# A change to a kernel

A Trainium2 kernel in raw Bass. Each change is traced through the code before it is run; then its result is given, and at the end why.

## The inputs

From the reference program:

~~~python
D_MODEL = 2048
BATCH = 1
SEQ = 512
DEPTH = 1
CHUNK = 64
D_MIX = D_MODEL
ATTN_WIDTH = D_MIX // 2
SSD_WIDTH = D_MIX - ATTN_WIDTH
ATTN_HEAD_DIM = 128
ATTN_Q_HEADS = ATTN_WIDTH // ATTN_HEAD_DIM
ATTN_KV_HEADS = 2
ROPE_THETA = 500000.0
ROPE_PARTIAL_DIV = 4
IDX_HEADS = 16
IDX_HEAD_DIM = 64
IDX_TOPK_MAX = 256
Q_BLOCK = 128
SSD_HEAD_DIM = 64
SSD_HEADS = SSD_WIDTH // SSD_HEAD_DIM
SSD_GROUPS = 4
SSD_HEADS_PER_GROUP = SSD_HEADS // SSD_GROUPS
SSD_STATE = 128
SSD_CONV = 4
SSD_CHUNK = CHUNK
SSD_XBC_WIDTH = SSD_WIDTH + 2 * SSD_GROUPS * SSD_STATE
DEEPNORM_ALPHA = (2.0 * DEPTH) ** 0.25
DEEPNORM_BETA = (8.0 * DEPTH) ** -0.25
LN_EPS = 1e-5
RMS_EPS = 1e-5
IN_WIDTHS = (
    ATTN_Q_HEADS * ATTN_HEAD_DIM,
    ATTN_KV_HEADS * ATTN_HEAD_DIM,
    ATTN_KV_HEADS * ATTN_HEAD_DIM,
    ATTN_WIDTH,
    IDX_HEADS * IDX_HEAD_DIM,
    IDX_HEAD_DIM,
    IDX_HEADS,
    SSD_WIDTH,
    SSD_XBC_WIDTH,
    SSD_HEADS,
)
IN_TOTAL = sum(IN_WIDTHS)
VALUE_COL = 2
def setup_inputs(seed=0):
    out = dict(first_inputs(seed))
    for name, value in second_inputs(seed + 1).items():
        if name != "x":
            out[name + "_2"] = value
    return out
def setup_inputs(seed=0):
    import zlib
    import numpy as np
    out = dict(_drawn_inputs(seed))
    spreads = {}
    factors = {'conv_b': 7.585,
     'ln_b': 3.834,
     'norm1_g_2': 5.291,
     'gm_norm_g_2': 8.0,
     'gm_bs_2': 4.269,
     'q_norm_g_2': 8.0,
     'k_norm_g_2': 8.0,
     'out_norm_g_2': 6.091,
     'norm2_g_2': 4.954,
     'b_group_2': 8.0,
     'b_route_2': 8.0}
    for name, (base, spread) in spreads.items():
        noise = np.random.default_rng([zlib.crc32(name.encode()), seed]).standard_normal(out[name].shape)
        drawn = base * np.exp(spread * noise) if base else spread * noise
        out[name] = __import__('jax').numpy.asarray(drawn.astype(out[name].dtype))
    for name, factor in factors.items():
        out[name] = (out[name] * factor).astype(out[name].dtype)
    return out
~~~

## The kernel

This version passes the check below. Parts that the changes do not touch are left out, as marked.

~~~python
import concourse.bass as bass
from concourse import mybir
from contextlib import ExitStack
import numpy as np
F32 = mybir.dt.float32
I32 = mybir.dt.int32
ALU = mybir.AluOpType
ACT = mybir.ActivationFunctionType
AX = mybir.AxisListType
P = 128
S = 512
D = 2048
TT = S // P
KD = D // P
BLK = 64
NE, NG, EPG, DE = 32, 4, 8, 256
NBLK = 48
# ... lines 18 to 26 left out
def host_constants():
# ... lines 28 to 30 left out
    def rope(rot, theta=500000.0):
        half = rot // 2
# ... lines 33 to 54 left out
    at, cols, out = 0, {}, []
    for name, a in parts.items():
        a = np.ascontiguousarray(a).astype(np.float32)
        cols[name] = (at, at + a.shape[1])
# ... lines 59 to 61 left out
CONST, COLS = host_constants()
class Steps:
    def __init__(self, eng, own):
        self.eng, self.own, self.n, self.last, self.counts = eng, own, 0, None, {}
    def do(self, ins, sem=None, value=None):
        if sem is None:
            self.n += 1
            ins.then_inc(self.own, 1)
            self.last = (self.own, self.n)
        else:
            if value is None:
                value = self.counts[sem.name] = self.counts.get(sem.name, 0) + 1
            ins.then_inc(sem, 1)
            self.last = (sem, value)
    def settle(self):
        self.eng.wait_ge(*self.last)
def program(nc, a, out):
    ctx = ExitStack()
    with ctx:
        def sb(name, shape, dt=F32):
            return ctx.enter_context(nc.sbuf_tensor(name, shape, dt))
        sems = {}
        def sem(name):
            if name not in sems:
                sems[name] = ctx.enter_context(nc.semaphore(name))
            return sems[name]
        RX = sb("RX", [P, 8192])
        RH = sb("RH", [P, 8192])
        RM = sb("RM", [P, 8192])
        RW = sb("RW", [P, 8192])
        RA = sb("RA", [P, 10240])
        RG = sb("RG", [P, 6144])
        cst = sb("cst", [P, CONST.shape[1]])
        C = {k: cst[:, i:j] for k, (i, j) in COLS.items()}
        ident = C["ident"]
        ps = [ctx.enter_context(nc.psum_tensor(f"bank{i}", [P, 512], F32)) for i in range(8)]
        X = RX[:, :].rearrange("p (k t) -> p k t", k=KD)
        H = RH[:, :].rearrange("p (t d) -> p t d", t=TT)
# ... lines 100 to 102 left out
        macc = RG[:, 0:2048]
# ... lines 104 to 108 left out
        SL = RA[:, 2048:4096].rearrange("p (s t) -> p s t", s=4)
# ... lines 110 to 118 left out
        Z = RM[:, 0:4096].rearrange("p (t e) -> p t e", t=TT)
# ... lines 120 to 126 left out
        Pb = [x.rearrange("p (h n) -> p h n", h=4) for x in (RA[:, 4608:6656], RX[:, 2048:4096])]
        T = RA[:, 4608:6656].rearrange("p (t n) -> p t n", t=TT)
        PT = [x.rearrange("p (k n) -> p k n", k=4) for x in (RA[:, 6656:8704], RX[:, 4096:6144])]
        RT = RA[:, 6656:7680].rearrange("p (s n) -> p s n", s=2)
        TK = RA[:, 8704:9216].rearrange("p (t n) -> p t n", t=TT)
        lng = RA[:, 0:2048]
        lnb = RA[:, 2048:4096]
# ... lines 134 to 139 stand in the diff
        V2 = RA[:, 6144:8192].rearrange("p (t e) -> p t e", t=TT)
        SQ = RA[:, 8192:10240].rearrange("p (t e) -> p t e", t=TT)
        qT2 = RM[:, 0:2048].rearrange("p (h t) -> p h t", h=4)
        kT2 = RM[:, 2048:4096].rearrange("p (h t) -> p h t", h=4)
        Y = RM[:, 4096:8192].rearrange("p (t e) -> p t e", t=TT)
        yT = RX[:, 0:4096].rearrange("p (k t) -> p k t", k=8)
        off = [0, 512, 896, 1152]
        TRI = 1280
        SPall, ATall, EAall = ([RX[:, b + TRI * w:b + TRI * (w + 1)] for w in range(2)] for b in (0, 2 * TRI, 4 * TRI))
        def tri(part, j):
# ... lines 150 to 166 stand in the diff
        dtb = sb("dtb", [P, 16])
        alog = sb("alog", [P, 16])
# ... lines 169 to 193 left out
        MV = sb("MV", [P, 6, KD])
        bmod = sb("bmod", [P, 6, KD])
        lmod = sb("lmod", [P, 6, KD])
        n1g = sb("n1g", [P, KD])
        n2g = sb("n2g", [P, KD])
        G1 = sb("G1", [P, KD])
        G2 = sb("G2", [P, KD])
        bst = RA[:, 6144:6240].rearrange("p (t c s) -> p t c s", t=TT, c=4)
        mv = sb("mv", [P, TT, 2])
        gmg = RG[:, 2048:2560]
        WS = RG[:, 2560:3072].rearrange("p (g t) -> p g t", g=4)
        WR = RG[:, 3072:3648].rearrange("p (k e) -> p k e", k=KD)
# ... lines 206 to 223 left out
        nbk = sb("nbk", [P, NE])
        bend = sb("bend", [P, NE])
# ... lines 226 to 240 stand in the diff
        chunks += [("small", w_in, None, 96, 16, True)]
        chunks += [("z", w_in, C_Z + 512 * i, 512, 16, True) for i in range(2)]
# ... lines 243 to 254 left out
        for c, ch in enumerate(chunks):
            for q in range(ch[4] // 4):
# ... lines 257 to 259 left out
                loads.append((c, q))
# ... lines 261 to 286 left out
        for kt in range(KD):
# ... lines 288 to 342 left out
        def filled(eng, key):
            b, n = use[key]
            eng.wait_ge(bank_full[b], n + 1)
            return ps[b]
# ... lines 347 to 351 left out
        def barrier(eng, me, who=("pe", "act", "dve")):
            eng.sem_inc(phase[me], 1)
# ... lines 354 to 361 left out
        mod_landed = [sem("mod_landed0"), sem("mod_landed1")]
        mod_used = sem("mod_used")
# ... lines 364 to 370 stand in the diff
            return row.partition_broadcast(P)
        @block.sync
        def _(sp):
            ws = a["conv_w"][0].rearrange("t (j p) -> (t j) p", p=P)
            SMALL.append((cst[:, :], a["const"]))
            SMALL.append((ccol[:, :], a["c_2"].rearrange("b (p k) -> (b p) k", k=KD)))
            SMALL.append((packrow[0:64, :], ws))
            SMALL.append((packrow[64:80, :], a["conv_b"].rearrange("l (j p) -> (l j) p", p=P)))
            SMALL.append((packrow[80:88, :], a["ssd_norm_w"].rearrange("l (j p) -> (l j) p", p=P)))
            SMALL.append((packrow[88:96, :], a["out_norm_g_2"].rearrange("l (j p) -> (l j) p", p=P)))
            SMALL.append((packrow[96:97, :], a["q_norm_g_2"]))
            SMALL.append((packrow[97:98, :], a["k_norm_g_2"]))
            SMALL.append((packrow[98:102, :], a["gm_bs_2"][0]))
# ... lines 384 to 393 stand in the diff
            n = 0
            for c, q in loads:
# ... lines 396 to 408 left out
                if n == 4:
                    for dst, src in SMALL[1:]:
                        sp.dma_start(dst, src).then_inc(small_landed, 16)
            sp.wait_ge(sem("routed"), 1)
# ... lines 413 to 420 stand in the diff
                    for u in range(2):
                        e = sp.value_load(blki[0:1, bass.ds(i * 2 + u, 1)], min_val=0, max_val=NE - 1)
                        sp.wait_ge(sem(f"up_done{u}"), i + 1)
                        sp.dma_start(WGt[u], wgv[e]).then_inc(sem(f"wg_landed{u}"), 16)
                        sp.dma_start(WUt[u], wuv[e]).then_inc(sem(f"wu_landed{u}"), 16)
                        sp.wait_ge(sem(f"down_done{u}"), i + 1)
                        sp.dma_start(WDt[u], wdv[e]).then_inc(sem(f"wd_landed{u}"), 16)
        @block.gpsimd
        def _(pool):
            st = Steps(pool, sem("pool_done"))
            st.do(nc.gpsimd.memset(zidx[:, :], 0))
            st.settle()
            pool.dma_start(slot_d.rearrange("(p n) o -> p (n o)", p=P), zidx[:, :]).then_inc(sem("idx_cleared"), 16)
            wm = a["w_mod_2"].rearrange("(p k) n -> p k n", k=KD)
            for s in range(6 * KD):
                v, kt = divmod(s, KD)
                if s == 40:
                    for me in ("pe", "act", "dve"):
                        pool.wait_ge(phase[me], 1)
                    pool.wait_ge(small_landed, 16 * N_SMALL)
# ... lines 441 to 457 left out
                if s == 75:
                    for me in ("pe", "act", "dve"):
                        pool.wait_ge(phase[me], 3)
                    st.do(nc.gpsimd.memset(RX[:, 0:D], 0.0))
                    st.settle()
                    spare = ys_d[16 * BLK:, :].rearrange("(n p) d -> p n d", p=P)
                    pool.dma_start(spare, RX[:, 0:D].unsqueeze(1).to_broadcast([P, (NBLK - 16) * BLK // P, D])).then_inc(sem("ys_cleared"), 16)
                pool.dma_start(mring[:, s % 2, :], wm[:, kt, v * D:(v + 1) * D]).then_inc(mod_landed[s % 2], 16)
            pool.wait_ge(sem("routed"), 1)
            pool.wait_ge(sem("idx_cleared"), 16)
# ... lines 468 to 486 stand in the diff
                with pool.If(i * 2 < blocks):
                    gather(i * 2 + 1, 1, i)
# ... lines 489 to 491 left out
            for tt in range(TT):
                if tt >= 2:
                    pool.wait_ge(sem("picked_used"), tt - 1)
                for k in range(2):
                    pool.indirect_dma_start(out=picked[tt % 2][k], out_offset=None, in_=ys_d,
                                            in_offset=bass.IndirectOffsetOnAxis(ap=sli[:, k, tt:tt + 1], axis=0)).then_inc(sem(f"picked_landed{tt % 2}"), 16)
        @block.tensor
        def _(pe):
            def claim(key):
# ... lines 501 to 503 left out
                return ps[b]
# ... lines 505 to 511 left out
            def transposes(key, srcs):
                bk = claim(key)
                for n, src in enumerate(srcs):
                    ins = nc.tensor.transpose(bk[0:src.shape[1], n * P:n * P + src.shape[0]], src, ident[0:src.shape[0], 0:src.shape[0]])
                full(ins, key)
            def project(c):
# ... lines 518 to 520 left out
                for kt in range(kk):
# ... lines 522 to 524 left out
                    for j in range(4):
                        key = ("P", c, j)
                        if kt == 0:
                            banks.append(claim(key))
# ... lines 529 to 534 left out
                        if kt == kk - 1:
                            full(ins, key)
                            if j == 3:
                                pe.wait_ge(*last[0])
                                pe.sem_inc(slot_free, 1)
                        elif kt % 4 == 3 and j == 3:
                            ins.then_inc(slot_free, 1)
            def mod_sum(v):
# ... lines 543 to 549 stand in the diff
                i = c - first[kind]
                for key in posts(c):
                    j = key[2]
                    if kind == "xbc":
                        pe.wait_ge(sem("silu_done"), 4 * i + j + 1)
                        src = SL[:, j, :] if i < 2 else bfm[:, j, :]
                        transposes(key, [src[:, tt * P:(tt + 1) * P] for tt in range(TT)])
# ... lines 557 to 565 left out
            def index_scores():
                pe.wait_ge(sem("index_turned"), 1)
                for hd, i in IX:
                    bk = claim(("IX", i, hd))
                    lo, nk = 64 * (hd % 2), (i + 1) * P
                    full(nc.tensor.matmul(bk[:, 0:nk], qiT[lo:lo + 64, hd // 2, i * P:nk], kiT[lo:lo + 64, 0:nk], start=True, stop=True),
# ... lines 572 to 577 left out
                full(nc.tensor.matmul(bk[:, 64:128], C["ones"], flat, start=True, stop=True), "cum")
# ... lines 579 to 595 left out
            pe.wait_ge(small_landed, 16 * N_SMALL)
# ... lines 597 to 606 left out
                nc.tensor.matmul(bk[:, :], C["before"], neg_ident.unsqueeze(1).to_broadcast([P, SR, P]), start=True, stop=True)
# ... lines 608 to 660 left out
            bar()
            pe.wait_ge(sem("xn_ready"), 2)
# ... lines 663 to 669 stand in the diff
            bar()
            for tt in range(TT):
# ... lines 672 to 680 left out
            def log_a(h):
                pe.wait_ge(sem("fail_ready"), h + 1)
                for j in range(4):
                    bk = ps[use["Z", h, j][0]]
                    n = S - P * j
                    for jj in range(j, 4):
                        nc.tensor.matmul(bk[:, (jj - j) * P:n], C["neg_from"] if jj == j else C["neg_ones"], tri(SPall[h % 2], jj),
                                         start=False, stop=False, skip_group_check=True)
                    ins = nc.tensor.matmul(bk[:, 0:P], ident, C["not_before"], start=False, stop=True, skip_group_check=True)
# ... lines 690 to 713 left out
            stage(4)
            bar()
# ... lines 716 to 722 stand in the diff
            for tt in range(TT):
                for kt in range(KD):
                    ins = nc.tensor.matmul(bk[:, tt * 36:(tt + 1) * 36], X[:, kt, tt * P:(tt + 1) * P], WR[:, kt, :], start=kt == 0, stop=kt == KD - 1)
# ... lines 726 to 728 left out
            for tt in range(TT):
                for s in range(tt + 1):
                    nc.tensor.matmul(bk[:, tt * NE:(tt + 1) * NE], C["before"] if s == tt else C["ones"], EM[:, s, :], start=s == 0, stop=s == tt)
            for s in range(TT):
                ins = nc.tensor.matmul(bk[:, P:P + NE], C["ones"], EM[:, s, :], start=s == 0, stop=s == TT - 1)
# ... lines 734 to 736 left out
            blocks = pe.value_load(nbi[0:1, 0:1], min_val=1, max_val=NBLK)
            for name in ("up_done", "down_done", "t_done"):
                for u in range(2):
                    pe.sem_inc(sem(f"{name}{u}"), 1)
            def turn(block, w, before):
                pe.wait_ge(sem(f"xg_landed{w}"), before * 16 + 16)
# ... lines 743 to 771 stand in the diff
        def _(act):
            st = Steps(act, sem("act_done"))
            def fn(dst, src, func, s=None, v=None, **kw):
                st.do(nc.scalar.activation(dst, src, func, **kw), s, v)
# ... lines 776 to 780 left out
            act.wait_ge(small_landed, 16 * N_SMALL)
            fn(csil[:, :], ccol[:, :], ACT.Silu, sem("csil_ready"))
            for kt in range(1, KD, 2):
                bk = filled(act, ("xT", kt))
                fn(X[:, kt, :], bk[:, :], ACT.Copy, *freed(("xT", kt)))
            st.settle()
            act.sem_inc(xT_act, 8)
            def take_post(c):
                kind = chunks[c][0]
                i = c - first[kind]
                for key in posts(c):
                    j = key[2]
                    bk = filled(act, key)
                    if kind == "xbc":
                        src = bk[:, :].rearrange("p (t e) -> p t e", t=TT)
                        dst = xs[:, :, (4 * i + j) * P:(4 * i + j + 1) * P] if i < 2 else btm[:, :, j * P:(j + 1) * P]
# ... lines 797 to 809 left out
            def work(c):
                kind = chunks[c][0]
                i = c - first[kind]
                for j in range(4):
                    key = ("P", c, j)
                    if kind == "xbc":
                        act.wait_ge(sem("conv_done"), 4 * i + j + 1)
                        dst = SL[:, j, :] if i < 2 else (bfm if i == 2 else cfm)[:, j, :]
                        fn(dst, CV[:, j % 2, :], ACT.Silu, sem("silu_done"))
# ... lines 819 to 837 left out
                    elif kind == "out2":
# ... lines 839 to 841 left out
                        act.sem_inc(sem("part_squared"), 1)
                    elif kind == "v2":
                        fn(V2[:, j, :], filled(act, key)[:, :], ACT.Copy, *freed(key))
                if kind in ("small", "q", "kv", "qi", "va", "q2", "k2"):
                    st.settle()
                    act.sem_inc(sem("copied"), 1)
# ... lines 848 to 850 left out
            def stage(n):
                for c in STAGES[n]:
                    if c > STAGES[n][0]:
                        take_post(c - 1)
                    if c == IX_AT:
                        st.settle()
                        act.sem_inc(sem("index_turned"), 1)
# ... lines 858 to 879 left out
            def decays(i):
# ... lines 881 to 889 left out
                act.sem_inc(sem("diff_exp"), 1)
            def squares(i):
# ... lines 892 to 895 left out
                act.sem_inc(sem("ms_summed"), 1)
# ... lines 897 to 909 left out
            def exps(k):
# ... lines 911 to 917 left out
                act.sem_inc(sem("exp_done"), 1)
            exps(0)
            for k, (i, g) in enumerate(GROUPS):
# ... lines 921 to 924 left out
                for kb in range(i + 1):
                    key = ("PT", i, g, kb)
                    fn(PT[k % 2][:, kb, :], filled(act, key)[:, :], ACT.Copy, *freed(key))
                    st.settle()
                    act.sem_inc(sem("pt_ready"), 1)
# ... lines 930 to 932 left out
            act.dma_start(lng, bcast_row(a["ln_g"][0])).then_inc(sem("ln_landed"), 16)
            act.dma_start(lnb, bcast_row(a["ln_b"][0])).then_inc(sem("ln_landed"), 16)
# ... lines 935 to 942 stand in the diff
            def norm_hidden(n):
                act.wait_ge(sem("msq_ready"), n + 1)
                fn(rs[:, 0:4], rs[:, 0:4], ACT.Sqrt, sem("msq_root"))
                st.settle()
                for tt in range(TT // 2, TT):
                    fn(XN[:, tt, :], H[:, tt, :], ACT.Copy, sem("xn_ready_act"), scale=rs[:, tt:tt + 1])
# ... lines 949 to 955 left out
            act.sem_inc(sem("squares_done"), 1)
            norm_hidden(0)
            for kt in range(1, KD, 2):
                key = ("hT", kt)
                fn(X[:, kt, :], filled(act, key)[:, :], ACT.Identity, *freed(key), scale=G1[:, kt:kt + 1], bias=MV[:, 0, kt:kt + 1])
# ... lines 961 to 967 left out
            for pair in (0, 2):
# ... lines 969 to 972 left out
                for h in (pair, pair + 1):
                    if h >= 2:
                        filled(act, ("O", h - 2))
                    for j in range(4):
                        act.wait_ge(sem("log_a_ready"), 4 * h + j + 1)
                        fn(tri(ATall[h % 2], j), ps[use["Z", h, j][0]][:, 0:S - P * j], ACT.Exp, *freed(("Z", h, j)))
                    st.settle()
                    act.sem_inc(sem("a_ready"), 1)
            act.wait_ge(sem("mean_ready"), 4)
            fn(rs[:, 0:32], rs[:, 0:32], ACT.Sqrt, sem("root_ready"))
            for ct in range(8):
                key = ("yT", ct)
                fn(yT[:, ct, :], filled(act, key)[:, :], ACT.Copy, *freed(key), scale=pack[:, 88 + ct:89 + ct])
            bar()
            act.wait_ge(sem("mod_out"), 6)
            for n, v in enumerate((2, 5)):
# ... lines 989 to 995 stand in the diff
            for kt in range(1, KD, 2):
                key = ("h2T", kt)
                fn(X[:, kt, :], filled(act, key)[:, :], ACT.Identity, *freed(key), scale=G2[:, kt:kt + 1], bias=MV[:, 3, kt:kt + 1])
            st.settle()
            act.sem_inc(sem("h2T_act"), 8)
            act.dma_start(xn2_d.rearrange("(t p) d -> p t d", p=P), XN).then_inc(sem("xn_stored"), 16)
# ... lines 1002 to 1006 left out
            bar()
            act.wait_ge(sem("routed"), 1)
# ... lines 1009 to 1025 stand in the diff
            for tt in range(TT):
                act.wait_ge(sem("out_ready"), tt + 1)
                act.dma_start(out[0, tt * P:(tt + 1) * P, :], H[:, tt, :]).then_inc(sem("out_stored"), 16)
            act.wait_ge(sem("out_stored"), 16 * TT)
        @block.vector
        def _(dve):
# ... lines 1032 to 1036 left out
            def tt_(dst, x, y, op, s=None, n=None):
                st.do(v.tensor_tensor(dst, x, y, op), s, n)
            def ts(dst, x, s1, s2, op0, op1=None, s=None, n=None):
                if op1 is None:
                    st.do(v.tensor_scalar(dst, x, s1, None, op0), s, n)
                else:
                    st.do(v.tensor_scalar(dst, x, s1, s2, op0, op1), s, n)
            def stt(dst, x, sc, y, op0, op1, s=None, n=None):
                st.do(v.scalar_tensor_tensor(out=dst, in0=x, scalar=sc, in1=y, op0=op0, op1=op1), s, n)
            def per(x, shape):
                return x.unsqueeze(len(x.shape)).to_broadcast(shape)
            mod_step = [0]
            def mod_steps(n):
                for _ in range(n):
                    s = mod_step[0]
                    vec, kt = divmod(s, KD)
# ... lines 1053 to 1061 left out
                    if kt == KD - 1:
                        st.settle()
                        dve.sem_inc(mod_ready, 1)
            def mod_take(vec):
# ... lines 1066 to 1069 left out
                tt_(MV[:, vec, :], MV[:, vec, :], lmod[:, vec, :], ALU.add, sem("mod_out"))
# ... lines 1071 to 1087 left out
            def index_sums():
                for m, (hd, i) in enumerate(IX):
# ... lines 1090 to 1095 left out
                    if hd == 0:
                        ts(BIAS[i], r, w, None, ALU.mult, s=sem("relu_used"))
# ... lines 1098 to 1124 left out
            dve.wait_ge(small_landed, 16 * N_SMALL)
# ... lines 1126 to 1128 left out
            dve.sem_inc(xT_dve, 8)
# ... lines 1130 to 1151 left out
            def work(c):
                kind = chunks[c][0]
                i = c - first[kind]
                if kind == "xbc":
                    for j in range(4):
# ... lines 1157 to 1168 left out
                        dve.sem_inc(sem("conv_done"), 1)
                elif kind == "small":
# ... lines 1171 to 1176 left out
                    dve.sem_inc(sem("ki_ready"), 1)
                elif kind in ("q", "kv", "qi"):
# ... lines 1179 to 1185 left out
                    dve.sem_inc(sem("rope_ready"), 1)
                elif kind == "out":
                    if i == 0:
                        dve.wait_ge(x_landed, 32 * TT)
                    for tt in range(TT):
                        key = ("P", c, tt)
                        part = H[:, tt, i * 512:(i + 1) * 512]
                        stt(part, part, ALPHA, filled(dve, key)[:, :], ALU.mult, ALU.add, *freed(key))
                        st.settle()
                        st.do(v.bn_stats(bst[:, tt, i, :], part))
                elif kind in ("va", "q2", "k2"):
# ... lines 1197 to 1208 left out
                    tt_(x, x, per(rs[:, 0:16], [P, 16, P]), ALU.mult)
                    st.settle()
                    if kind == "va":
                        tt_(VA, VA, gmg[:, :].unsqueeze(1).to_broadcast([P, TT, 512]), ALU.mult)
                    else:
# ... lines 1214 to 1220 stand in the diff
                        st.settle()
                        part = H[:, tt, i * 512:(i + 1) * 512]
                        tt_(part, part, gtmp, ALU.add, sem("part_ready"))
# ... lines 1224 to 1243 left out
            def middle(i):
# ... lines 1245 to 1248 left out
                dve.sem_inc(sem("decay_ready"), 1)
            def back(i):
                c, g = divmod(i, SG)
                cols = slice(g * 256, (g + 1) * 256)
# ... lines 1253 to 1266 left out
                if i < 12:
# ... lines 1268 to 1276 left out
                    dve.sem_inc(sem("state_ready"), 1)
# ... lines 1278 to 1285 left out
            for i in range(16):
                c, g = divmod(i, SG)
                z = Z[:, c, g * 256:(g + 1) * 256]
                ts(z, z, rs[:, i:i + 1], None, ALU.mult, s=sem("gated_ready"))
# ... lines 1290 to 1292 left out
            def logits(k):
# ... lines 1294 to 1304 left out
                ts(nm[:, k % 2, :], mx[:, k % 2, :], -1.0, None, ALU.mult, s=sem("max_ready"))
            def normalise(k):
# ... lines 1307 to 1311 left out
                tt_(p, p, per(rc[:, k % 2, :], [P, 4, nk]), ALU.mult, sem("probs_ready"))
# ... lines 1313 to 1346 left out
            def norm_hidden(n):
                inv_mean(rs[:, 0:4], ss[:, 0:4], D, 1e-6, sem("msq_ready"))
                dve.wait_ge(sem("msq_root"), n + 1)
                for tt in range(TT // 2):
                    ts(XN[:, tt, :], H[:, tt, :], rs[:, tt:tt + 1], None, ALU.mult, s=sem("xn_ready"))
# ... lines 1352 to 1362 left out
            for tt in range(TT):
                key = ("SPG", tt)
                bk = filled(dve, key)
                for g in range(4):
                    cols = slice(g * P, (g + 1) * P)
                    stt(Y[:, tt, cols], bk[:, cols], pack[:, 98 + g:99 + g], UA[:, tt, cols], ALU.add, ALU.mult,
                        *(freed(key) if g == 3 else (None, None)))
            def negative_abs(h):
# ... lines 1371 to 1380 left out
                dve.sem_inc(sem("abs_ready"), 1)
            def softplus(h):
# ... lines 1383 to 1385 left out
                for j in range(4):
                    part = tri(SPall[h % 2], j)[:, 0:P]
                    tt_(part, part, C["before"], ALU.mult)
                st.settle()
                dve.sem_inc(sem("fail_ready"), 1)
# ... lines 1391 to 1411 left out
            tt_(x, x, per(rs[:, 0:32], [P, 32, P]), ALU.mult, sem("y_ready"))
# ... lines 1413 to 1427 left out
            dve.sem_inc(sem("h2T_dve"), 8)
# ... lines 1429 to 1435 left out
            tt_(oh[:, :, :], gl, per(gm1[:, :], [P, TT, 4]), ALU.is_equal, sem("group_in"))
# ... lines 1437 to 1483 left out
            tt_(cnt, per(nbk[:, :], [P, NE, 8]), C["thresholds"].unsqueeze(1).to_broadcast([P, NE, 8]), ALU.is_gt)
# ... lines 1485 to 1487 left out
            st.do(v.tensor_tensor_scan(bend[:, :], C["ones"][:, 0:NE], nbk[:, :], 0.0, ALU.mult, ALU.add))
# ... lines 1489 to 1491 left out
            stt(slot[:, :, :], nbk[:, :].unsqueeze(1).to_broadcast([P, TT, NE]), float(BLK), bk[:, 0:P].rearrange("p (t e) -> p t e", t=TT),
                ALU.mult, ALU.add, *freed("rank"))
            st.settle()
            for k, E in enumerate((E1, E2)):
                tt_(E[:, :, :], E[:, :, :], slot[:, :, :], ALU.mult)
                st.settle()
# ... lines 1498 to 1504 stand in the diff
            st.do(v.tensor_reduce(blke[:, :], wide, AX.X, ALU.add))
            st.settle()
            ts(blke[:, :], blke[:, :], NE - 1.0, None, ALU.min)
            st.settle()
            st.do(v.tensor_copy(blki[:, :], blke[:, :]))
            st.do(v.tensor_copy(nbi[:, :], bend[0:1, NE - 1:NE]))
            st.settle()
# ... lines 1512 to 1542 stand in the diff
                y0, y1 = picked[tt % 2]
                dve.wait_ge(sem(f"picked_landed{tt % 2}"), 32 * (tt // 2 + 1))
# ... lines 1545 to 1549 left out
                dve.sem_inc(sem("picked_used"), 1)
_INS = ["x", "w_in", "w_out", "conv_w", "conv_b", "dt_bias", "a_log", "d_skip", "ssd_norm_w", "ln_g", "ln_b", "c_2",
        "w_mod_2", "b_mod_2", "mod_layer_2", "norm1_g_2", "w_in_2", "gm_norm_g_2", "gm_ws_2", "gm_bs_2", "q_norm_g_2",
        "k_norm_g_2", "out_norm_g_2", "w_out_2", "norm2_g_2", "w_group_2", "b_group_2", "w_route_2", "b_route_2",
        "w_gate_2", "w_up_2", "w_down_2"]
def kernel(**inputs):
# ... lines 1556 to 1559 left out
    for name in _INS:
        arr = np.ascontiguousarray(inputs[name])
        arrays[f"in_{name}"] = arr
        args[name] = nc.dram_tensor(f"in_{name}", arr.shape, mybir.dt.from_np(arr.dtype), kind="ExternalInput").ap()
# ... lines 1564 to 1569 left out
~~~

## The check

Each version is built for the chip and then run in the instruction-level simulator with its race detector on. The run must end, and the outputs must be finite and agree with the reference within bounds. A version can fail by a data race, a semaphore race, a deadlock, NaN or inf, wrong values, a read of memory that it has not written, or a refusal by the build. The simulator fills memory that was never written with NaN and refuses most reads of bytes that still belong to an earlier tile. The race detector takes semaphore waits and drains, with what follows from them, as order. Queue order serves between TensorE's matmuls and transposes, except in the row-tile case below; on another engine it does not order a compute instruction's write after an earlier compute instruction's read, whatever the distance. It also counts as data races, when nothing orders them, two engines on one PSUM bank and 32-partition quadrant, reads included; two matmuls from different row tiles of one tiling mode into one bank and quadrant; and two Pool instructions in which different Q7 cores both read or both write the same 16 partitions, the cores being counted from each operand's start partition. A wait on an engine's compute instruction covers its earlier compute instructions. Most reads of SBUF or PSUM bytes last written under another tensor's name are refused, padding included.

## Change 1, to the kernel above

~~~diff
--- before.py
+++ after.py
@@ -134,6 +134,7 @@
         junk = RA[:, 4096:6144]
         XN = RM[:, :].rearrange("p (t d) -> p t d", t=TT)
         XNx = RM[:, :].rearrange("p (t q k) -> p t k q", t=TT, k=KD)
+        XNh = RM[:, :].rearrange("p (t h q j) -> p t h j q", t=TT, h=2, j=8)
         VA = RA[:, 0:2048].rearrange("p (t e) -> p t e", t=TT)
         UA = RA[:, 2048:4096].rearrange("p (t e) -> p t e", t=TT)
         T2 = RA[:, 4096:6144].rearrange("p (t e) -> p t e", t=TT)
@@ -150,17 +151,18 @@
             return part[:, off[j]:off[j] + S - P * j]
         YSQ = RX[:, 4096:8192].rearrange("p (t e) -> p t e", t=TT)
         gate = RA[:, 0:2048]
-        gate2 = RA[:, 7680:9728]
+        gate2 = RA[:, 7680:8704]
         gtmp = RA[:, 2048:2560]
-        WGt = [RX[:, 4096 * u:4096 * (u + 1)].rearrange("p (k n) -> p k n", k=KD) for u in range(2)]
-        WUt = [RM[:, 4096 * u:4096 * (u + 1)].rearrange("p (k n) -> p k n", k=KD) for u in range(2)]
+        WGt = [RX[:, 4096 * u:4096 * (u + 1)].rearrange("p (h j n) -> p h j n", h=2, j=8) for u in range(2)]
+        WUt = [RM[:, 4096 * u:4096 * (u + 1)].rearrange("p (h j n) -> p h j n", h=2, j=8) for u in range(2)]
         WDt = [RW[:, 4096 * u:4096 * (u + 1)].rearrange("p (m n) -> p m n", m=2) for u in range(2)]
-        xg = [RG[0:BLK, 2048 * u:2048 * (u + 1)] for u in range(2)]
-        xgx = [RG[0:BLK, 2048 * u:2048 * (u + 1)].rearrange("p (q k) -> p k q", k=KD) for u in range(2)]
-        xgT = [RG[:, 4096 + 1024 * u:4096 + 1024 * (u + 1)].rearrange("p (k s) -> p k s", k=KD) for u in range(2)]
-        yb = [RA[0:BLK, 2048 * u:2048 * (u + 1)] for u in range(2)]
-        xmul = RA[:, 4096:5120].rearrange("p (k s) -> p k s", k=KD)
-        SGt = [RA[:, 5120 + 128 * u:5248 + 128 * u] for u in range(2)]
+        xg = [RG[:, 2048 * u:2048 * u + 1024] for u in range(2)]
+        xgx = [RG[:, 2048 * u:2048 * u + 1024].rearrange("p (q j) -> p j q", j=8) for u in range(2)]
+        xgT = [RG[:, 4096 + 1024 * u:4096 + 1024 * (u + 1)].rearrange("p (j h s) -> p j h s", j=8, h=2) for u in range(2)]
+        yb = [RA[:, 2048 * u:2048 * u + 1024] for u in range(2)]
+        xmul = RA[:, 4096:5120].rearrange("p (j h s) -> p j h s", j=8, h=2)
+        GUs = [RA[:, 5632 + 256 * u:5888 + 256 * u] for u in range(2)]
+        SGt = [RA[:, 5120 + 128 * u:5248 + 128 * u].rearrange("p (m s) -> p m s", m=2) for u in range(2)]
         hb = [RA[:, 5376 + 128 * u:5504 + 128 * u].rearrange("p (m s) -> p m s", m=2) for u in range(2)]
         picked = [[RX[:, 4096 * u + 2048 * k:4096 * u + 2048 * (k + 1)] for k in range(2)] for u in range(2)]
         SM = sb("SM", [P, TT, 96])
@@ -226,15 +228,15 @@
         slot = RA[:, 6896:7024].rearrange("p (t e) -> p t e", t=TT)
         sl = sb("sl", [P, 2, TT])
         sli = sb("sli", [P, 2, TT], I32)
-        toki = sb("toki", [P, TT], I32)
+        toki = sb("toki", [P, TT, 2], I32)
         blke = RA[0:1, 1792:1840]
         blki = sb("blki", [1, NBLK], I32)
         nbi = sb("nbi", [1, 1], I32)
-        zidx = RM[:, 2048:2048 + (NBLK + 2) * BLK // P].bitcast(I32)
-        IDX = [sb(f"IDX{u}", [BLK, 1], I32) for u in range(2)]
+        zidx = RM[:, 2048:2048 + (NBLK + 2) * BLK // P * 2].bitcast(I32)
+        IDX = [sb(f"IDX{u}", [P, 1], I32) for u in range(2)]
         gates_d = nc.dram_tensor("gates_d", (2, D), F32, kind="Internal").ap()
         xn2_d = nc.dram_tensor("xn2_d", (S, D), F32, kind="Internal").ap()
-        slot_d = nc.dram_tensor("slot_d", ((NBLK + 2) * BLK, 1), I32, kind="Internal").ap()
+        slot_d = nc.dram_tensor("slot_d", ((NBLK + 2) * BLK, 2), I32, kind="Internal").ap()
         ys_d = nc.dram_tensor("ys_d", (NBLK * BLK, D), F32, kind="Internal").ap()
         w_in, w_out, w_in2, w_out2 = a["w_in"][0], a["w_out"][0], a["w_in_2"][0], a["w_out_2"][0]
         chunks = [("xbc", w_in, C_XBC + 512 * i, 512, 16, False) for i in range(4)]
@@ -364,7 +366,7 @@
         mod_ready = sem("mod_ready")
         xT_dve, xT_act = sem("xT_dve"), sem("xT_act")
         SMALL = []
-        N_SMALL = 17
+        N_SMALL = 23
         PH_MOE = 10
         block = ctx.enter_context(nc.Block())
         def bcast_row(row):
@@ -384,10 +386,16 @@
             SMALL.append((dtb[:, :], bcast_row(a["dt_bias"][0])))
             SMALL.append((alog[:, :], bcast_row(a["a_log"][0])))
             SMALL.append((dsk[:, :], bcast_row(a["d_skip"][0])))
-            SMALL.append((bmod[:, :, :], a["b_mod_2"].rearrange("(v p k) -> p v k", v=6, k=KD)))
-            SMALL.append((lmod[:, :, :], a["mod_layer_2"][0].rearrange("(v p k) -> p v k", v=6, k=KD)))
+            by_k = lambda x, v: x[v * D:(v + 3) * D].rearrange("(v p k) -> p v k", v=3, k=KD)
+            by_half = lambda x, v: x[v * D:(v + 1) * D].rearrange("(h q j) -> q h j", h=2, j=8)
+            for dst, src in ((bmod, a["b_mod_2"]), (lmod, a["mod_layer_2"][0])):
+                SMALL.append((dst[:, 0:3, :], by_k(src, 0)))
+                for vec in (3, 4):
+                    SMALL.append((dst[:, vec, :].rearrange("q (h j) -> q h j", h=2), by_half(src, vec)))
+            SMALL.append((bmod[:, 5, :], a["b_mod_2"][5 * D:6 * D].rearrange("(p k) -> p k", k=KD)))
+            SMALL.append((lmod[:, 5, :], a["mod_layer_2"][0, 5 * D:6 * D].rearrange("(p k) -> p k", k=KD)))
             SMALL.append((n1g[:, :], a["norm1_g_2"][0].rearrange("(p k) -> p k", k=KD)))
-            SMALL.append((n2g[:, :], a["norm2_g_2"][0].rearrange("(p k) -> p k", k=KD)))
+            SMALL.append((n2g[:, :].rearrange("q (h j) -> q h j", h=2), by_half(a["norm2_g_2"][0], 0)))
             SMALL.append((br[:, 0:4], bcast_row(a["b_group_2"][0])))
             SMALL.append((br[:, 4:36], bcast_row(a["b_route_2"][0])))
             sp.dma_start(*SMALL[0]).then_inc(sem("const_landed"), 16)
@@ -413,8 +421,8 @@
             for me in ("pe", "act", "dve"):
                 sp.wait_ge(phase[me], PH_MOE)
             blocks = sp.value_load(nbi[0:1, 0:1], min_val=1, max_val=NBLK)
-            wgv = a["w_gate_2"][0].rearrange("e (p k) n -> e p k n", k=KD)
-            wuv = a["w_up_2"][0].rearrange("e (p k) n -> e p k n", k=KD)
+            wgv = a["w_gate_2"][0].rearrange("e (h p j) n -> e p h j n", h=2, j=8)
+            wuv = a["w_up_2"][0].rearrange("e (h p j) n -> e p h j n", h=2, j=8)
             wdv = a["w_down_2"][0].rearrange("e (m p) n -> e p m n", p=P)
             with sp.Fori(0, NBLK // 2) as i:
                 with sp.If(i * 2 < blocks):
@@ -468,19 +476,21 @@
             for k in range(2):
                 for tt in range(TT):
                     pool.indirect_dma_start(out=slot_d, out_offset=bass.IndirectOffsetOnAxis(ap=sli[:, k, tt:tt + 1], axis=0),
-                                            in_=toki[:, tt:tt + 1], in_offset=None).then_inc(sem("idx_stored"), 16)
+                                            in_=toki[:, tt, :], in_offset=None).then_inc(sem("idx_stored"), 16)
             pool.wait_ge(sem("idx_stored"), 128)
             pool.wait_ge(sem("xn_stored"), 16)
             for me in ("pe", "act", "dve"):
                 pool.wait_ge(phase[me], PH_MOE)
             blocks = pool.value_load(nbi[0:1, 0:1], min_val=1, max_val=NBLK)
             slot_rows = slot_d.rearrange("(b s) o -> b s o", s=BLK)
+            xn2_rows = xn2_d.rearrange("t (h d) -> (t h) d", h=2)
             def gather(block, w, before):
                 pool.wait_ge(sem(f"t_done{w}"), before + 1)
-                pool.dma_start(IDX[w][:, :], slot_rows[block]).then_inc(sem(f"id_landed{w}"), 16)
-                pool.wait_ge(sem(f"id_landed{w}"), before * 16 + 16)
+                for half in range(2):
+                    pool.dma_start(IDX[w][64 * half:64 * half + 64, :], slot_rows[block][:, half:half + 1], allow_slow_non_contiguous=True).then_inc(sem(f"id_landed{w}"), 16)
+                pool.wait_ge(sem(f"id_landed{w}"), before * 32 + 32)
                 pool.sem_inc(sem("pool_passed"), 1)
-                pool.indirect_dma_start(out=xg[w], out_offset=None, in_=xn2_d,
+                pool.indirect_dma_start(out=xg[w], out_offset=None, in_=xn2_rows,
                                         in_offset=bass.IndirectOffsetOnAxis(ap=IDX[w][:, 0:1], axis=0)).then_inc(sem(f"xg_landed{w}"), 16)
             gather(0, 0, 0)
             with pool.Fori(0, NBLK // 2) as i:
@@ -543,7 +553,8 @@
                 bk = claim(("mod", v))
                 pe.wait_ge(mod_ready, v + 1)
                 for kt in range(KD):
-                    ins = nc.tensor.matmul(bk[:, kt:kt + 1], macc[:, kt:D:KD], C["ones"][:, 0:1], start=True, stop=True)
+                    cols = slice(kt // 8 * 1024 + kt % 8, (kt // 8 + 1) * 1024, 8) if v in (3, 4) else slice(kt, D, KD)
+                    ins = nc.tensor.matmul(bk[:, kt:kt + 1], macc[:, cols], C["ones"][:, 0:1], start=True, stop=True)
                 full(ins, ("mod", v))
             def post(c):
                 kind = chunks[c][0]
@@ -663,7 +674,7 @@
             pe.wait_ge(sem("xn_ready_act"), 2)
             for kt in range(KD):
                 transposes(("hT", kt), [XNx[:, tt, kt, :] for tt in range(TT)])
-            pe.wait_ge(sem("late_landed"), 64)
+            pe.wait_ge(sem("late_landed"), 96)
             transposes("wsT", [WS[:, g, :] for g in range(4)])
             bar()
             stage(3)
@@ -716,7 +727,7 @@
             pe.wait_ge(sem("xn_ready"), 4)
             pe.wait_ge(sem("xn_ready_act"), 4)
             for kt in range(KD):
-                transposes(("h2T", kt), [XNx[:, tt, kt, :] for tt in range(TT)])
+                transposes(("h2T", kt), [XNh[:, tt, kt // 8, kt % 8, :] for tt in range(TT)])
             pe.wait_ge(sem("h2T_dve"), 8)
             pe.wait_ge(sem("h2T_act"), 8)
             bk = claim("router")
@@ -743,29 +754,37 @@
                 if block is not None:
                     pe.wait_ge(sem("t_taken"), block + 1)
                 pe.sem_inc(sem("pe_passed"), 1)
-                for kt in range(KD):
-                    ins = nc.tensor.transpose(ps[kt // 8][:, (kt % 8) * BLK:(kt % 8 + 1) * BLK], xgx[w][:, kt, :], ident[0:BLK, 0:BLK])
+                for j in range(8):
+                    ins = nc.tensor.transpose(ps[j // 4][:, (j % 4) * P:(j % 4 + 1) * P], xgx[w][:, j, :], ident)
                 ins.then_inc(sem(f"t_done{w}"), 1)
             turn(None, 0, 0)
             with pe.Fori(0, NBLK // 2) as i:
                 with pe.If(i * 2 < blocks):
                     for u in range(2):
                         pe.wait_ge(sem("xt_ready"), i * 2 + u + 1)
+                        pe.wait_ge(sem("gu_copied"), i * 2 + u + 1)
+                        pe.wait_ge(sem(f"wg_landed{u}"), i * 16 + 16)
+                        pe.wait_ge(sem(f"wu_landed{u}"), i * 16 + 16)
+                        for h in range(2):
+                            for j in range(8):
+                                for lo, w in ((0, WGt[u]), (64, WUt[u])):
+                                    ins = nc.tensor.matmul(ps[2][lo:lo + 64, 0:256], xgT[u][:, j, h, :], w[:, h, j, :],
+                                                           start=h + j == 0, stop=h + j == 8)
+                        ins.then_inc(sem(f"up_done{u}"), 1)
+                        pe.wait_ge(sem("gu_copied"), i * 2 + u + 2)
                         pe.wait_ge(sem("h_ready"), i * 2 + u + 1)
-                        for w, bk, land in ((WGt[u], ps[2], f"wg_landed{u}"), (WUt[u], ps[3], f"wu_landed{u}")):
-                            pe.wait_ge(sem(land), i * 16 + 16)
-                            for m in range(2):
-                                for kt in range(KD):
-                                    ins = nc.tensor.matmul(bk[:, m * BLK:(m + 1) * BLK], w[:, kt, m * P:(m + 1) * P], xgT[u][:, kt, :],
-                                                           start=kt == 0, stop=kt == KD - 1)
-                        ins.then_inc(sem(f"up_done{u}"), 1)
+                        for m in range(2):
+                            ins = nc.tensor.transpose(ps[3][:, m * P:(m + 1) * P], GUs[u][:, m * P:(m + 1) * P], ident)
+                        ins.then_inc(sem("gu_turned"), 1)
                         turn(i * 2 + u + 1, 1 - u, i + u)
                         pe.wait_ge(sem("h_ready"), i * 2 + u + 2)
                         pe.wait_ge(sem(f"wd_landed{u}"), i * 16 + 16)
                         pe.wait_ge(sem("y_taken_dve"), i * 2 + u + 1)
-                        for n in range(4):
+                        for n in range(2):
                             for m in range(2):
-                                ins = nc.tensor.matmul(ps[4 + n][0:BLK, :], hb[u][:, m, :], WDt[u][:, m, n * 512:(n + 1) * 512], start=m == 0, stop=m == 1)
+                                for half in range(2):
+                                    ins = nc.tensor.matmul(ps[4 + n][64 * half:64 * half + 64, :], hb[u][:, m, :],
+                                                           WDt[u][:, m, 1024 * half + n * 512:1024 * half + (n + 1) * 512], start=m == 0, stop=m == 1)
                         ins.then_inc(sem(f"down_done{u}"), 1)
             pe.sem_inc(phase["pe"], 1)
         @block.scalar
@@ -935,8 +954,10 @@
             bar()
             act.dma_start(gmg, bcast_row(a["gm_norm_g_2"][0])).then_inc(sem("late_landed"), 16)
             act.dma_start(WS, a["gm_ws_2"][0].rearrange("g t q -> t g q")).then_inc(sem("late_landed"), 16)
-            act.dma_start(WR[:, :, 0:4], a["w_group_2"][0].rearrange("(p k) n -> p k n", k=KD)).then_inc(sem("late_landed"), 16)
-            act.dma_start(WR[:, :, 4:36], a["w_route_2"][0].rearrange("(p k) n -> p k n", k=KD)).then_inc(sem("late_landed"), 16)
+            for h in range(2):
+                part = slice(1024 * h, 1024 * h + 1024)
+                act.dma_start(WR[:, 8 * h:8 * h + 8, 0:4], a["w_group_2"][0, part].rearrange("(q j) n -> q j n", j=8)).then_inc(sem("late_landed"), 16)
+                act.dma_start(WR[:, 8 * h:8 * h + 8, 4:36], a["w_route_2"][0, part].rearrange("(q j) n -> q j n", j=8)).then_inc(sem("late_landed"), 16)
             act.wait_ge(sem("var_ready"), 1)
             act.wait_ge(sem("ys_cleared"), 16)
             fn(rs[:, 0:4], rs[:, 0:4], ACT.Sqrt, sem("var_root"))
@@ -989,7 +1010,8 @@
                 act.dma_start(gates_d[n].rearrange("(p k) -> p k", k=KD), MV[:, v, :]).then_inc(sem("gate_stored"), 16)
             act.wait_ge(sem("gate_stored"), 32)
             act.dma_start(gate, bcast_row(gates_d[0])).then_inc(sem("gate_landed"), 16)
-            act.dma_start(gate2, bcast_row(gates_d[1])).then_inc(sem("gate_landed"), 16)
+            for half in range(2):
+                act.dma_start(gate2[64 * half:64 * half + 64, :], gates_d[1, 1024 * half:1024 * half + 1024].partition_broadcast(64)).then_inc(sem("gate_landed"), 16)
             stage(4)
             bar()
             norm_hidden(1)
@@ -1009,17 +1031,20 @@
             blocks = act.value_load(nbi[0:1, 0:1], min_val=1, max_val=NBLK)
             ysb = ys_d.rearrange("(b s) d -> b s d", s=BLK)
             for u in range(2):
-                act.sem_inc(sem(f"y_stored{u}"), 16)
+                act.sem_inc(sem(f"y_stored{u}"), 32)
             with act.Fori(0, NBLK // 2) as i:
                 with act.If(i * 2 < blocks):
                     for u in range(2):
                         act.wait_ge(sem(f"up_done{u}"), i + 2)
-                        nc.scalar.activation(SGt[u], ps[2][:, 0:P], ACT.Silu).then_inc(sem("silu_gate"), 1)
+                        nc.scalar.activation(GUs[u], ps[2][:, 0:256], ACT.Copy).then_inc(sem("gu_copied"), 1)
+                        act.wait_ge(sem("gu_turned"), i * 2 + u + 1)
+                        nc.scalar.activation(SGt[u], ps[3][:, 0:256].rearrange("p (m x s) -> p m x s", m=2, x=2)[:, :, 0, :], ACT.Silu).then_inc(sem("silu_gate"), 1)
                         act.wait_ge(sem("y_taken_dve"), i * 2 + u + 2)
-                        act.dma_start(ysb[i * 2 + u], yb[u]).then_inc(sem(f"y_stored{u}"), 16)
+                        for half in range(2):
+                            act.dma_start(ysb[i * 2 + u][:, 1024 * half:1024 * half + 1024], yb[u][64 * half:64 * half + 64, :]).then_inc(sem(f"y_stored{u}"), 16)
             pairs = (blocks + 1) // 2
-            act.wait_ge(sem("y_stored0"), pairs * 16 + 16)
-            act.wait_ge(sem("y_stored1"), pairs * 16 + 16)
+            act.wait_ge(sem("y_stored0"), pairs * 32 + 32)
+            act.wait_ge(sem("y_stored1"), pairs * 32 + 32)
             act.sem_inc(phase["act"], 1)
             for me in ("dve", "pe"):
                 act.wait_ge(phase[me], PH_MOE + 1)
@@ -1214,7 +1239,7 @@
                         dve.sem_inc(sem("norm_ready"), 1)
                 elif kind == "out2":
                     if i == 0:
-                        dve.wait_ge(sem("gate_landed"), 32)
+                        dve.wait_ge(sem("gate_landed"), 48)
                     for tt in range(TT):
                         key = ("P", c, tt)
                         tt_(gtmp, filled(dve, key)[:, :], gate[:, i * 512:(i + 1) * 512], ALU.mult, *freed(key))
@@ -1498,7 +1523,8 @@
                 st.do(v.tensor_reduce(sl[:, k, :], E[:, :, :], AX.X, ALU.add))
             st.settle()
             st.do(v.tensor_copy(sli[:, :, :], sl[:, :, :]))
-            st.do(v.tensor_copy(toki[:, :], C["tokens"]))
+            ts(toki[:, :, 0], C["tokens"], 2.0, None, ALU.mult)
+            ts(toki[:, :, 1], C["tokens"], 2.0, 1.0, ALU.mult, ALU.add)
             wide = RA[0:1, 256:256 + NBLK * NE].rearrange("p (b e) -> p b e", e=NE)
             tt_(wide, bend[0:1, :].unsqueeze(1).to_broadcast([1, NBLK, NE]), per(C["block_no"][0:1, :], [1, NBLK, NE]), ALU.is_le)
             st.settle()
@@ -1512,31 +1538,33 @@
             dve.sem_inc(sem("routed"), 1)
             bar()
             blocks = dve.value_load(nbi[0:1, 0:1], min_val=1, max_val=NBLK)
-            for name in ("t_taken", "h_ready", "y_taken_dve"):
+            for name in ("t_taken", "h_ready", "y_taken_dve", "gu_copied"):
                 dve.sem_inc(sem(name), 1)
             def take_turned(block, w, before):
                 dve.wait_ge(sem(f"t_done{w}"), before + 2)
                 dve.wait_ge(sem(f"up_done{w}"), before + 1)
                 for n in range(2):
-                    half = slice(8 * n, 8 * n + 8)
-                    ins = v.tensor_tensor(xmul[:, half, :], ps[n][:, :].rearrange("p (k s) -> p k s", s=BLK),
-                                          per(G2[:, half], [P, 8, BLK]), ALU.mult)
+                    part = slice(4 * n, 4 * n + 4)
+                    ins = v.tensor_tensor(xmul[:, part], ps[n][:, :].rearrange("p (j h s) -> p j h s", j=4, h=2),
+                                          per(by_chunk(G2[:, :])[:, part], [P, 4, 2, BLK]), ALU.mult)
                 ins.then_inc(sem("t_taken"), 1)
                 dve.wait_ge(sem("t_taken"), block + 2)
-                v.tensor_tensor(xgT[w], xmul, per(MV[:, 3, :], [P, KD, BLK]), ALU.add).then_inc(sem("xt_ready"), 1)
+                v.tensor_tensor(xgT[w], xmul, per(by_chunk(MV[:, 3, :]), [P, 8, 2, BLK]), ALU.add).then_inc(sem("xt_ready"), 1)
+            def by_chunk(x):
+                return x.rearrange("p (h j) -> p j h", h=2)
             take_turned(0, 0, 0)
             with dve.Fori(0, NBLK // 2) as i:
                 with dve.If(i * 2 < blocks):
                     for u in range(2):
                         dve.wait_ge(sem("silu_gate"), i * 2 + u + 1)
-                        v.tensor_tensor(hb[u], SGt[u].rearrange("p (m s) -> p m s", m=2), ps[3][:, 0:P].rearrange("p (m s) -> p m s", m=2),
+                        v.tensor_tensor(hb[u], SGt[u], ps[3][:, 0:256].rearrange("p (m x s) -> p m x s", m=2, x=2)[:, :, 1, :],
                                         ALU.mult).then_inc(sem("h_ready"), 1)
                         take_turned(i * 2 + u + 1, 1 - u, i + u)
                         dve.wait_ge(sem(f"down_done{u}"), i + 2)
-                        dve.wait_ge(sem(f"y_stored{u}"), i * 16 + 16)
-                        for n in range(4):
+                        dve.wait_ge(sem(f"y_stored{u}"), i * 32 + 32)
+                        for n in range(2):
                             part = slice(n * 512, (n + 1) * 512)
-                            ins = v.tensor_tensor(yb[u][:, part], ps[4 + n][0:BLK, :], gate2[0:BLK, part], ALU.mult)
+                            ins = v.tensor_tensor(yb[u][:, part], ps[4 + n][:, :], gate2[:, part], ALU.mult)
                         ins.then_inc(sem("y_taken_dve"), 1)
             dve.sem_inc(phase["dve"], 1)
             for tt in range(TT):
~~~

### Trace

1. Hunks in order.
   - `XNh` is a new view of RM.
   - `gate2` shrinks to RA 7680:8704. WGt/WUt are viewed `h j n`; xg, xgx, xgT, yb, xmul and SGt are reshaped; GUs is new at RA 5632:6144.
   - toki is [P,TT,2], zidx has twice the columns, IDX has 128 rows, slot_d is two wide.
   - `N_SMALL` is 23; bmod and lmod loads are split, and the n2g load is rearranged by half.
   - wgv/wuv are split by half; scatter and gather use half rows; id_landed steps by 32.
   - mod_sum uses other columns for v 3 and 4; late_landed goes to 96; h2T uses XNh.
   - The PE loop puts gate and up in ps[2], transposes into ps[3], and puts down in ps[4..5].
   - Router weight loads, gate2 loads, the ACT loop, gate_landed 48, toki values and the DVE loop follow.

2. Small loads. The list had const, ccol, seven packrow entries, dtb, alog, dsk, bmod, lmod, n1g, n2g and two br: 18 entries, 17 in `SMALL[1:]`. Now bmod and lmod give 3 each in the loop plus one each for vector 5, so 8 replace 2. That makes 23, equal to `N_SMALL`. Vectors 0..2 are covered by `by_k(src, 0)`, 3 and 4 by `by_half`, 5 alone: every column of both tiles is written.

3. Is one feature order used everywhere for norm 2? The intended order is column kt = 8h+j, partition q, feature 1024h+8q+j. For kt=0 mod_sum takes 0:1024:8; for kt=9 it takes 1025:2048:8; for kt=15, 1031:2048:8. Each has 128 columns and is feature 1024h+j+8q. `by_half` reads `(h q j) -> q h j`, the same. XNh splits the row `(h q j)`, and index `[kt // 8, kt % 8]` matches. WR rows 8h..8h+7 come from rows 1024h + 8q + j. wgv and wuv use `(h p j)`. All agree. Vector 5 stays `(p k)` in mod_sum, in its biases and in the gates_d store, so gates_d[1] is in natural order. The line producing G2 is left out; its operands now share a layout.

4. late_landed: gmg, WS and four WR loads are 96, the PE wait. gate_landed: one gate load plus two half loads are 48, the DVE wait. Both waits need the complete sum.

5. Tokens and slots. `toki[:, :, 0]` = 2t, `[:, :, 1]` = 2t+1, small exact integers; later settles on DVE precede routed. slot_d has 3200 rows of 2; `(p n) o` gives 25*2=50 per partition, equal to zidx's 3200/128*2. The zidx source grows from RM 2048:2073 to 2048:2098. Who overwrites RM 2048:2098 while that DMA reads? Z at t=2 begins at column 2048, and its first 512-wide part held the old range and holds the new. The Z-writing lines and their order are left out.

6. Gather. IDX[w] partition 64*half+s receives column `half` of the slot row. Row 2t+half of `xn2_rows` is token t's half, 1024 floats, and xg[w] is [128,1024]. id_landed for w=0: first call waits 32 after two DMAs, next (before=1) waits 64, the last index being 24 with 800. Every wait equals all increments issued so far, so no partial mixture can satisfy it. Refill of IDX follows t_done{w}, whose transposes follow xg_landed{w}, so the earlier index read is finished. Padding slots hold 0,0 and gather finite rows. The largest block is 48, inside 50.

7. Turning. Eight transposes of a [128,128] stride-8 view fill ps[0] for j 0..3 and ps[1] for j 4..7, four times 128 columns each. DVE reads `p (j h s)`, s=64. The G2 operand is j step 1, h step 8, s step 0: three free dimensions. The Trainium skill's scalar-operand page names tensor_tensor's layout as three 3-D patterns, with partitions handled by a channel count (SBUF page), so three free dimensions fit. xmul and xgT are contiguous. `by_chunk` is defined before the first call of take_turned.

8. Gate and up. `start=h + j == 0` is true only at h=0, j=0. Could `stop=h + j == 8` fire early? h=0 reaches 7; h=1 reaches 8 only at j=7. Both lo values open a group in ps[2]; the first covers partitions 0:64, the second 64:128. By the skill's PSUM page `first_mm` clears bank times written quadrants, so quadrants 0,1 and 2,3 stay apart. K is 128 throughout, so there is a single row tile. Output columns 256 fit a bank.

9. Handshake, block 0: xt_ready 1; gu_copied 1 from DVE's seed; matmuls; up_done0 becomes 2. ACT waits `up_done ≥ i + 2` = 2, copies [128,256] to GUs[0], gu_copied 2. PE waits 2 and h_ready 1 (seed), transposes to ps[3], gu_turned 1. ACT waits 1, silu, silu_gate 1. DVE waits 1, writes hb, h_ready 2. PE meanwhile turns block 1, then waits h_ready 2, wd_landed, y_taken_dve 1 (seed), and runs down. DVE's take_turned for block 1 needs t_done1=2 and up_done1=1 (seed), both available. Then down_done0=2 and y_stored0=32 (seed). y_taken_dve 2 releases ACT's two stores.
   Block 1 (i=0,u=1): gu_copied waits 2 then 3, gu_turned 2, h_ready 2 then 3. At i=10, u=1: gu_copied 22 then 23, gu_turned 22. At i=23,u=1, gu_copied 48 then 49. No circle appears. Can ACT increment gu_copied before DVE's seed? Its copy needs matmuls that waited for the seed, so no.

10. Reuse. ps[2] is rewritten after gu_copied b+1, ACT's read of block b-1. ps[3] is rewritten after h_ready b+1, which follows silu_gate, so both readers are done; ACT and DVE reads of that bank are ordered by silu_gate. GUs[u] is rewritten after ACT saw gu_turned for the previous block. SGt[u] is rewritten after ACT's wait on y_taken_dve of an earlier block, past DVE's hb read. hb[u] is rewritten after DVE waited down_done{u}. xgT[w] is rewritten after up_done{w}. SP's reload of WG and WU waits up_done{u}, now attached to the last of both products.

11. Layout of h. After transposing, partition is e within m, and columns are x*64+s with gate x=0 and up x=1. ACT takes x=0, DVE x=1, both [128,2,64]; DVE has just one PSUM input. That matches WDt's `(m p)`.

12. Down. ps[4+n][64*half..] takes WD columns 1024*half + n*512. Start at m=0 for each half touches different quadrants. gate2 partition half holds gates 1024*half onward, and the stores put yb's half at columns 1024*half. y_stored: seed 32, plus 32 per trip; trip 1 waits 64; final wait is pairs*32+32.

13. Overlaps in RA: yb 0:1024 and 2048:3072, xmul to 5120, SGt to 5376, hb to 5632, GUs 5632:6144, gate2 from 7680. No overlap inside the loop. RG: xg ends at 1024 and 3072, xgT starts at 4096. Earlier users on partitions 64..127 are behind the PH_MOE phase. Whether a left-out tile at RA 5632:6144 lives past routing is not printed; T2 there is from the attention part.

14. Weighing: no fault was found in layouts, counts or ordering. The riskiest new access is PE's transpose of GUs into ps[3], closed by `pe.wait_ge(sem("gu_copied"), i * 2 + u + 2)` and the h_ready wait beside it. Remaining doubt lies in the wider zidx and in left-out aliases. The forecast is that the version passes.

Verdict before the run: it passes the check (chance of passing: 84 in 100).

### Result

The version passed the check. It also gave the right result on a Trainium2 chip.

## Why change 1 passed

A near version was refused by the build:

~~~text
ValueError: Your last dimension for slot_d ap.ap=[[2, 64]] isn't contiguous! This results in O(n) DMAs for 1 element each. Fix or silence with `dma_start(..., allow_slow_non_contiguous=True)` or `with nc.allow_non_contiguous_dma(reason=...)`, which add [1, 1] padding
  line 1595, in kernel: program(nc, args, out)
  line 436, in program: @block.gpsimd
  line 495, in _: gather(0, 0, 0)
  line 490, in gather: pool.dma_start(IDX[w][64 * half:64 * half + 64, :], slot_rows[block][:, half:half + 1]).then_inc(sem(f"id_landed{w}"), 16)
~~~

From that version to this one:

~~~diff
--- before.py
+++ after.py
@@ -488,5 +488,5 @@
                 pool.wait_ge(sem(f"t_done{w}"), before + 1)
                 for half in range(2):
-                    pool.dma_start(IDX[w][64 * half:64 * half + 64, :], slot_rows[block][:, half:half + 1]).then_inc(sem(f"id_landed{w}"), 16)
+                    pool.dma_start(IDX[w][64 * half:64 * half + 64, :], slot_rows[block][:, half:half + 1], allow_slow_non_contiguous=True).then_inc(sem(f"id_landed{w}"), 16)
                 pool.wait_ge(sem(f"id_landed{w}"), before * 32 + 32)
                 pool.sem_inc(sem("pool_passed"), 1)
~~~

The place where it could most easily have broken is the narrow index load. `slot_d` became two columns wide, so `slot_rows[block][:, half:half + 1]` picks one int32 per row at a step of two elements. The near version's build stopped at that `pool.dma_start` inside `gather(0, 0, 0)`, naming `ap.ap=[[2, 64]]` as a last dimension that "isn't contiguous". The only differing line adds `allow_slow_non_contiguous=True`, one of the fixes the message itself offers.

The deciding rule, a builder check on the last dimension of a DMA pattern, comes from the message. The Trainium skill's page on DMA bandwidth and descriptors gives the reason: such a pattern lowers to one descriptor per element. Here that is 64 elements per half and 128 per block, a cost but not a wrong value. With one column the rows were adjacent, so the old load `slot_rows[block]` did not meet the check.

The values then hold because each half fills its own 64 rows of `IDX[w]`, and the gather starts only after `before * 32 + 32`, the full count of both loads. `toki` holds 2t and 2t+1, which are the rows of token t in `xn2_rows`. This version passed the check and gave the right result on the chip.

The trace in hindsight. Steps 6 to 12 carried the forecast: layouts, counts and reuse of the banks all recount correctly. Step 6, however, checked the values and waits of the index load and never asked whether a source stepping two elements is accepted, nor mentioned `allow_slow_non_contiguous=True`; that flag alone separates this version from the refused one. Step 14 therefore named a different access as riskiest.

Steps 3, 5, 6 and 13 lean on left-out lines: the one producing G2, the order of the Z writes, the later `gather` call behind the 24 and 48, and the earlier users of RA 5632:6144. The pass settles these doubts for the tested inputs: no race was reported from the wider `zidx` or from `GUs`, and the values agreed.

To carry over. When a DRAM table gains a column and a DMA then reads one column of it, check the last dimension's step in the source pattern and whether the call carries `allow_slow_non_contiguous=True`, besides checking values and semaphore counts.
